# A change to a kernel

A Trainium2 kernel in Tile. Each change is traced through the code before it is run; then its result is given, and at the end why.

## The inputs

From the reference program:

~~~python
D_MODEL = 1024
BATCH = 1
SEQ = 512
DEPTH = 2
N_A_LAYERS = DEPTH // 2
N_B_LAYERS = DEPTH - N_A_LAYERS
SSM_EXPAND = 2
D_INNER = SSM_EXPAND * D_MODEL
SSM_HEAD_DIM = 64
SSM_HEADS = D_INNER // SSM_HEAD_DIM
SSM_GROUPS = 4
SSM_HEADS_PER_GROUP = SSM_HEADS // SSM_GROUPS
SSM_STATE = 128
SSM_CONV = 4
SSM_CHUNK = 128
SSM_CONV_DIM = D_INNER + 2 * SSM_GROUPS * SSM_STATE
SSM_IN_DIM = D_INNER + SSM_CONV_DIM + SSM_HEADS
ATT_HEAD_DIM = 64
ATT_HEADS = D_MODEL // (2 * ATT_HEAD_DIM)
ATT_V_DIM = 2 * ATT_HEAD_DIM
ATT_BLOCK = 128
K_DIM = ATT_HEADS * 2 * ATT_HEAD_DIM
V_TOTAL = ATT_HEADS * ATT_V_DIM
NUM_BUCKETS = 32
MAX_DISTANCE = 128
FFN_DIM = 256 * ((8 * D_MODEL // 3 + 255) // 256)
FFN_CONV = 3
EPS = 1e-6
kernel_name = 'yoco_mamba2_diffattn_convffn'
_drawn_inputs = setup_inputs
def setup_inputs(seed: int = 0) -> dict:
    key = jax.random.key(seed)
    ks = jax.random.split(key, 32)
    f32 = jnp.float32
    def nrm(k, shape, scale):
        return jax.random.normal(k, shape, f32) * scale
    def gain(k, shape):
        return 1.0 + 0.02 * jax.random.normal(k, shape, f32)
    na, nb = N_A_LAYERS, N_B_LAYERS
    dt = jnp.exp(jax.random.uniform(ks[6], (na, SSM_HEADS), f32)
                 * (math.log(0.1) - math.log(0.001)) + math.log(0.001))
    return {
        'x': nrm(ks[0], (BATCH, SEQ, D_MODEL), 1.0),
        'ssm_ln_g': gain(ks[1], (na, D_MODEL)),
        'ssm_in_w': nrm(ks[2], (na, D_MODEL, SSM_IN_DIM), D_MODEL ** -0.5),
        'ssm_conv_w': nrm(ks[3], (na, SSM_CONV, SSM_CONV_DIM), SSM_CONV ** -0.5),
        'ssm_conv_b': nrm(ks[4], (na, SSM_CONV_DIM), 0.02),
        'ssm_dt_bias': dt + jnp.log(-jnp.expm1(-dt)),
        'ssm_a_log': jnp.log(jax.random.uniform(ks[7], (na, SSM_HEADS), f32, 1.0, 16.0)),
        'ssm_d': gain(ks[8], (na, SSM_HEADS)),
        'ssm_norm_g': gain(ks[9], (na, D_INNER)),
        'ssm_out_w': nrm(ks[10], (na, D_INNER, D_MODEL), D_INNER ** -0.5),
        'kv_ln_g': gain(ks[11], (D_MODEL,)),
        'kv_w': nrm(ks[12], (D_MODEL, K_DIM + V_TOTAL), D_MODEL ** -0.5),
        'k_norm_g': gain(ks[13], (ATT_HEAD_DIM,)),
        'rel_bias': nrm(ks[14], (NUM_BUCKETS, ATT_HEADS), 0.5),
        'attn_ln_g': gain(ks[15], (nb, D_MODEL)),
        'q_w': nrm(ks[16], (nb, D_MODEL, K_DIM), D_MODEL ** -0.5),
        'q_norm_g': gain(ks[17], (nb, ATT_HEAD_DIM)),
        'lam_vecs': nrm(ks[18], (nb, 4, ATT_HEAD_DIM), 0.1),
        'subln_g': gain(ks[19], (nb, ATT_V_DIM)),
        'attn_out_w': nrm(ks[20], (nb, V_TOTAL, D_MODEL), V_TOTAL ** -0.5),
        'ffn_ln_g': gain(ks[21], (DEPTH, D_MODEL)),
        'ffn_up_w': nrm(ks[22], (DEPTH, D_MODEL, 2 * FFN_DIM), D_MODEL ** -0.5),
        'ffn_conv_w': nrm(ks[23], (DEPTH, FFN_CONV, 2 * FFN_DIM), FFN_CONV ** -0.5),
        'ffn_conv_b': nrm(ks[24], (DEPTH, 2 * FFN_DIM), 0.02),
        'ffn_down_w': nrm(ks[25], (DEPTH, FFN_DIM, D_MODEL), FFN_DIM ** -0.5),
    }
def setup_inputs(seed=0):
    import zlib
    import numpy as np
    out = dict(_drawn_inputs(seed))
    spreads = {}
    factors = {'ssm_d': 4.766,
     'ssm_norm_g': 3.038,
     'kv_ln_g': 4.692,
     'k_norm_g': 6.891,
     'attn_ln_g': 6.936,
     'q_norm_g': 6.978,
     'subln_g': 7.109,
     'ffn_ln_g': 3.266,
     'ffn_conv_b': 3.279}
    for name, (base, spread) in spreads.items():
        noise = np.random.default_rng([zlib.crc32(name.encode()), seed]).standard_normal(out[name].shape)
        drawn = base * np.exp(spread * noise) if base else spread * noise
        out[name] = jnp.asarray(drawn.astype(out[name].dtype))
    for name, factor in factors.items():
        out[name] = (out[name] * factor).astype(out[name].dtype)
    return out
~~~

## The kernel

This version passes the check below. Parts that the changes do not touch are left out, as marked.

~~~python
import math
from contextlib import ExitStack, nullcontext
import numpy as np
import concourse.bass as bass
from concourse import mybir
from concourse._compat import with_exitstack
F32 = mybir.dt.float32
F32R = mybir.dt.float32r
I32 = mybir.dt.int32
AF = mybir.ActivationFunctionType
ALU = mybir.AluOpType
AX = mybir.AxisListType
PSUM = bass.MemoryType.PSUM
DRAM = bass.MemoryType.DRAM
P = 128
T = 512
D = 1024
KB = D // P
NT = T // P
DI = 2048
NG = 4
NH = 32
HPG = 8
CONV_DIM = 3072
FFN = 2816
# ... lines 26 to 32 stand in the diff
LAM_INIT = 0.8 - 0.6 * math.exp(-0.3 * 1)
NBIAS = 640
@with_exitstack
def trunk_kernel(ctx: ExitStack, tc, x, ssm_ln_g, ssm_in_w, ssm_conv_w, ssm_conv_b, ssm_dt_bias,
                 ssm_a_log, ssm_d, ssm_norm_g, ssm_out_w, kv_ln_g, kv_w, k_norm_g, rel_bias,
                 attn_ln_g, q_w, q_norm_g, lam_vecs, subln_g, attn_out_w, ffn_ln_g, ffn_up_w,
                 ffn_conv_w, ffn_conv_b, ffn_down_w, out):
    nc = tc.nc
    act, dve, pool, pe, sync = nc.scalar, nc.vector, nc.gpsimd, nc.tensor, nc.sync
    cp = ctx.enter_context(tc.tile_pool(name="consts", bufs=1, side="right"))
    rp = ctx.enter_context(tc.tile_pool(name="residual", bufs=1, side="right"))
    wrp = ctx.enter_context(tc.tile_pool(name="raw", bufs=3, side="right"))
    gp = ctx.enter_context(tc.tile_pool(name="stream", bufs=1))
    wp = ctx.enter_context(tc.tile_pool(name="weights", bufs=3))
    pp = ctx.enter_context(tc.tile_pool(name="psum", bufs=4, space=PSUM))
    dp = ctx.enter_context(tc.tile_pool(name="scratch", bufs=1, space=DRAM))
    def mm_bank(name):
        return pp.tile([P, T], F32, tag="mm", name=name)
    def aux_bank(name):
        return pp.tile([P, T], F32, tag="aux", name=name)
    def w_cols(w, k0, nk, c0, ncol):
        return w[k0 * P:(k0 + nk) * P, c0:c0 + ncol].rearrange("(k p) c -> p k c", p=P), nk, ncol
    in_w, out_w = ssm_in_w[0], ssm_out_w[0]
    plan = []
    plan.append(("dt", *w_cols(in_w, 0, KB, DI + CONV_DIM, NH)))
    def in_chunk(col_block):
        return ("in%d" % col_block, *w_cols(in_w, 0, KB, col_block * P, P))
    def out_chunks(g):
        for c in range(4):
            plan.append(("out%d_%d" % (g, c), *w_cols(out_w, 4 * g, 4, c * 256, 256)))
    for g in range(NG):
        plan.append(in_chunk(32 + g))
        plan.append(in_chunk(36 + g))
        for b in range(4):
            plan.append(in_chunk(16 + 4 * g + b))
        for b in range(4):
            plan.append(in_chunk(4 * g + b))
        if g:
# ... lines 71 to 92 stand in the diff
    tok_plan("v0", kv_w, D, 32)
    tok_plan("k1", kv_w, 512, 32)
    tok_plan("q1", q_w[0], 512, 40)
    tok_plan("v1", kv_w, D + 512, 32)
    for i in range(2):
        for c in range(4):
            plan.append(("ao%d_%d" % (i, c), *w_cols(attn_out_w[0], 4 * i, 4, c * 256, 256)))
# ... lines 100 to 102 left out
    state = {"next": 0, "use": 0}
    pin = tc.keep_in_program_order
    class Weights:
        def __init__(self, i, behind=None):
            self.key, src, self.nk, self.ncol = plan[i][:4]
            self.gcol = plan[i][4] if len(plan[i]) > 4 else None
            self.n = self.nk * self.ncol
            self.raw = wrp.tile([P, 1024], F32, tag="raw", name="wr_" + self.key)
            if behind is not None:
                pin(act.activation(self.raw[:, 0:1], behind[:, 0:1], AF.Copy))
            sync.dma_start(self.cols(self.raw), src)
        def cols(self, t):
            return t[:, :self.n].rearrange("p (k c) -> p k c", k=self.nk)
        def high(self):
            self.wh = wp.tile([P, 1024], F32R, tag="wh", name="wh_" + self.key)
            self.wl = wp.tile([P, 1024], F32R, tag="wl", name="wl_" + self.key)
            return act.activation(self.wh[:, :self.n], self.raw[:, :self.n], AF.Copy)
        def halves(self):
            self.wh = wp.tile([P, 1024], F32R, tag="wh", name="wh_" + self.key)
            self.wl = wp.tile([P, 1024], F32R, tag="wl", name="wl_" + self.key)
            for i in range(2):
                h = slice(i * self.n // 2, (i + 1) * self.n // 2)
                pin(act.activation(self.wh[:, h], self.raw[:, h], AF.Copy))
        def low(self, eng=dve):
            ready.append((self.key, self.cols(self.wh), self.cols(self.wl)))
            return eng.tensor_tensor(out=self.wl[:, :self.n], in0=self.raw[:, :self.n],
                                     in1=self.wh[:, :self.n].bitcast(F32), op=ALU.subtract)
        def split(self):
            if self.gcol is None:
                self.high()
                self.low()
                return
            wh = self.wh = wp.tile([P, 1024], F32R, tag="wh", name="wh_" + self.key)
            wl = self.wl = wp.tile([P, 1024], F32R, tag="wl", name="wl_" + self.key)
            for k in range(self.nk):
                ks = slice(k * self.ncol, (k + 1) * self.ncol)
                g = c2[:, self.gcol + k:self.gcol + k + 1]
                act.activation(wh[:, ks], self.raw[:, ks], AF.Copy, scale=g)
                dve.scalar_tensor_tensor(out=wl[:, ks], in0=self.raw[:, ks], scalar=g,
                                         in1=wh[:, ks].bitcast(F32), op0=ALU.mult, op1=ALU.subtract)
            ready.append((self.key, self.cols(wh), self.cols(wl)))
        def both(self):
            self.w = wp.tile([P, 1024], F32R, tag="wh", name="w_" + self.key)
            wv = self.w[:, :2 * self.n].rearrange("p (k j c) -> p k j c", k=self.nk, j=2)
            pin(act.activation(wv[:, :, 0, :], self.cols(self.raw), AF.Copy))
            pin(dve.tensor_tensor(out=wv[:, :, 1, :], in0=self.cols(self.raw),
                                  in1=wv[:, :, 0, :].bitcast(F32), op=ALU.subtract))
            return wv
    pin = tc.keep_in_program_order
    def emit_chunk():
        i = state["next"]
# ... lines 154 to 160 stand in the diff
    def chunk(key):
        while state["next"] <= state["use"] + AHEAD and state["next"] < len(plan):
            emit_chunk()
        state["use"] += 1
        k, h, l = ready.pop(0)
        assert k == key, (k, key)
        return h, l
    def mm3(ps, wh, wl, xh, xl, start, stop):
        pe.matmul(ps, wh, xh, start=start, stop=False)
        pe.matmul(ps, wh, xl, start=False, stop=False)
        return pe.matmul(ps, wl, xh, start=False, stop=stop).ins
    def mm3_low_last(ps, wh, wl, xh, xl):
        pe.matmul(ps, wh, xh, start=True, stop=False)
        pe.matmul(ps, wl, xh, start=False, stop=False)
        pe.matmul(ps, wh, xl, start=False, stop=True)
# ... lines 176 to 186 left out
    g1 = cp.tile([P, KB], F32, name="g1")
    rs = cp.tile([P, NT], F32, name="rs")
    xTt = rp.tile([P, KB, T], F32, name="xT")
    xT = [xTt[:, k, :] for k in range(KB)]
    xgh = [gp.tile([P, T], F32R, name="xgh%d" % k) for k in range(KB)]
    xgl = [gp.tile([P, T], F32R, name="xgl%d" % k) for k in range(KB)]
# ... lines 193 to 198 left out
    bp = ctx.enter_context(tc.tile_pool(name="between", bufs=1, side="right"))
# ... lines 200 to 202 left out
    def param(dst, src, n):
        ps = aux_bank("pst")
        pe.transpose(ps[:, :n], src, ident[:n, :n])
        act.activation(dst, ps[:, :n], AF.Copy)
    def rsqrt(v, pl, name, shape, n):
# ... lines 208 to 214 left out
        for _ in range(3):
            dve.tensor_tensor(out=t, in0=v, in1=v, op=ALU.mult)
            dve.scalar_tensor_tensor(out=t, in0=t, scalar=-0.5, in1=m, op0=ALU.mult, op1=ALU.mult)
            last = dve.scalar_tensor_tensor(out=v, in0=t, scalar=1.5, in1=v, op0=ALU.add, op1=ALU.mult)
        return last.ins
    with tc.tile_pool(name="ph0", bufs=1) as p0:
        xt = [p0.tile([P, D], F32, name="xt%d" % b) for b in range(NT)]
        st0 = p0.tile([KB, P], F32, name="st0")
        st1 = p0.tile([120, P], F32, name="st1")
# ... lines 224 to 236 left out
        warm = aux_bank("warm")
        for _ in range(9):
            pin(pe.matmul(warm[:, :P], ones, ones, start=True, stop=True))
        sq = p0.tile([P, D], F32, name="xsq")
        def square(b):
            pin(act.activation(sq, xt[b], AF.Square, accum_out=rs[:, b:b + 1]))
        banks = {}
        order = (0, 2, 4, 6, 1, 3, 5, 7), (0, 2, 1, 3, 4, 6, 5, 7)
        def part(j, k):
            return banks[j, k // 2][:, (k % 2) * H:(k % 2 + 1) * H]
        def cols(j):
# ... lines 248 to 252 left out
        def low(j, k):
# ... lines 254 to 295 left out
        (wh, wl) = (c0.cols(c0.wh), c0.cols(c0.wl))
# ... lines 297 to 378 left out
        ps_b1 = mm_bank("ps_in36")
        (wh, wl) = (c1_.cols(c1_.wh), c1_.cols(c1_.wl))
        for k in range(KB):
            pin(pe.matmul(ps_b1, wh[:, k, :], xgh[k], start=k == 0, stop=False))
            pin(pe.matmul(ps_b1, wh[:, k, :], xgl[k], start=False, stop=False))
            b1_end = pin(pe.matmul(ps_b1, wl[:, k, :], xgh[k], start=False, stop=k == KB - 1))
        state["rs"] = rsqrt(rs, p0, "x", [P, NT], D)
        ps = aux_bank("pst")
# ... lines 387 to 395 left out
    def params_b():
# ... lines 397 to 404 left out
        dve.tensor_tensor(out=nlam[:, 1:2], in0=le[:, 1:2], in1=le[:, 0:1], op=ALU.subtract)
        dve.tensor_scalar(out=nlam[:, 1:2], in0=nlam[:, 1:2], scalar1=-LAM_INIT, scalar2=None, op0=ALU.add)
    def scaled(k, gcol):
        if gcol is None:
            act.activation(xgh[k], xT[k], AF.Copy)
            dve.tensor_tensor(out=xgl[k], in0=xT[k], in1=xgh[k].bitcast(F32), op=ALU.subtract)
            return
        g = c2[:, gcol + k:gcol + k + 1]
        act.activation(xgh[k], xT[k], AF.Copy, scale=g)
        dve.scalar_tensor_tensor(out=xgl[k], in0=xT[k], scalar=g, in1=xgh[k].bitcast(F32),
                                 op0=ALU.mult, op1=ALU.subtract)
    def rsqrt_act(v, pl, name, shape, n):
# ... lines 417 to 420 left out
        act.activation(v, v, AF.Exp, scale=-0.5)
# ... lines 422 to 424 left out
    def token_rsqrt(acc, pl, name, n):
        ps = aux_bank("tr_" + name)
        for b in range(NT):
            pe.transpose(ps[:, b * P:(b + 1) * P], acc[:, b * P:(b + 1) * P], ident)
# ... lines 429 to 432 left out
    def along_tokens(r, name):
        ps = aux_bank("al_" + name)
# ... lines 435 to 440 left out
    def lead_in(main, fill, num):
        left = True
        while left:
            next(main)
            for _ in range(num):
                left = left and next(fill, run) is not run
# ... lines 447 to 451 left out
                owed -= den
                next(fill, None)
        run(fill)
    def chain(*gens):
        for g in gens:
            yield from g
    class Norm:
# ... lines 459 to 471 stand in the diff
            act.activation(r, ps, AF.Copy)
            return r
        def col(self):
            return token_rsqrt(self.acc, self.pl, "n" + self.name, D)
    def add_to_stream(k, ps, gcol, norm):
        dve.tensor_tensor(out=xT[k], in0=ps, in1=xT[k], op=ALU.add)
        if norm is not None:
            scaled(k, gcol)
            norm.add(k)
    with tc.tile_pool(name="ssm_y", bufs=1) as yp, tc.tile_pool(name="ssm", bufs=1) as sp:
        def in_block(key):
            wh, wl = chunk(key)
            if key in ("in32", "in36"):
                return ps_b0 if key == "in32" else ps_b1
            ps = mm_bank("ps_" + key)
            for k in range(KB):
                state["last"] = mm3(ps, wh[:, k, :], wl[:, k, :], xgh[k], xgl[k], k == 0, k == KB - 1)
            return ps
        def conv_block(j, key, dst):
# ... lines 491 to 495 left out
            act.activation(tmp, u, AF.Identity, bias=c1[:, 96 + j:97 + j], scale=w(3))
# ... lines 497 to 501 left out
        with tc.issue_after(b1_end.ins):
            act.activation(rr[0], along_tokens(rs, "x"), AF.Copy)
        dtT = sp.tile([P, T], F32, tag="ctmp", name="dtT", bufs=2)[:2 * NH, :]
        act.activation(dtT, ps_dt[:2 * NH, :], AF.Copy)
        ps = aux_bank("ps_dtt")
# ... lines 507 to 512 left out
        s_, s2, po, A = [early[:, i * P:(i + 1) * P] for i in range(4)]
# ... lines 514 to 521 left out
        act.activation(s_, po, AF.Exp, scale=-1.0)
        dve.tensor_scalar(out=po, in0=s_, scalar1=2.0, scalar2=None, op0=ALU.add)
        dve.reciprocal(po, po)
        dve.tensor_tensor(out=s_, in0=s_, in1=po, op=ALU.mult)
        dve.tensor_tensor(out=s2, in0=s_, in1=s_, op=ALU.mult)
# ... lines 527 to 529 left out
        dve.scalar_tensor_tensor(out=po, in0=po, scalar=1.0, in1=s_, op0=ALU.add, op1=ALU.mult)
# ... lines 531 to 536 left out
        ps = aux_bank("ps_dec")
# ... lines 538 to 552 left out
        ps = aux_bank("ps_cum")
# ... lines 554 to 562 left out
        class Chunk:
# ... lines 564 to 650 left out
            def outputs(self):
                g, c, cs = self.g, self.c, self.cs
                ps = self.y
                for b in range(4):
                    x_ = self.xs[:, b, cs]
# ... lines 656 to 659 left out
        def out_proj(g, yh, yl, norm):
            for c in range(4):
                wh, wl = chunk("out%d_%d" % (g, c))
# ... lines 663 to 678 left out
        def z_steps(g, zs):
            for b in range(4):
                wh, wl = chunk("in%d" % (4 * g + b))
# ... lines 682 to 711 left out
        def woven(cs, g, zs):
# ... lines 713 to 723 left out
            with tc.manual_schedule(engines={mybir.EngineType.PE}):
                behind = 5 if g == 1 else 0
# ... lines 726 to 728 left out
        def normed(g, xs, rt):
            with tc.issue_after(state["last"]):
                r = along_tokens(rt, "g%d" % g)
            yh, yl = [], []
            for b in range(4):
                h = yp.tile([P, T], F32R, tag="yh", name="yh%d_%d" % (g, b), bufs=5)
                l = yp.tile([P, T], F32R, tag="yl", name="yl%d_%d" % (g, b), bufs=5)
                dve.scalar_tensor_tensor(out=xs[b], in0=xs[b], scalar=c2[:, 4 * g + b:4 * g + b + 1],
                                         in1=r, op0=ALU.mult, op1=ALU.mult)
                act.activation(h, xs[b], AF.Copy)
                dve.tensor_tensor(out=l, in0=xs[b], in1=h.bitcast(F32), op=ALU.subtract)
                yh.append(h)
                yl.append(l)
# ... lines 742 to 744 left out
        for g in range(NG):
# ... lines 746 to 767 left out
            acc = None
            for b in range(4):
                dve.tensor_tensor(out=xs[b], in0=xs[b], in1=zs[b], op=ALU.mult)
                sq = sp.tile([P, T], F32, tag="gsq", name="gsq%d_%d" % (g, b), bufs=2)
                act.activation(sq, xs[b], AF.Square)
                if b == 0:
                    acc = sq
                else:
                    a2 = sp.tile([P, T], F32, tag="gacc", name="gacc%d_%d" % (g, b), bufs=2)
                    (pool if b == 1 and g else dve).tensor_tensor(out=a2, in0=acc, in1=sq, op=ALU.add)
                    acc = a2
            factor = lambda: token_rsqrt(acc, sp, "g%d" % g, 512)
# ... lines 780 to 782 left out
            elif g < NG - 1:
# ... lines 784 to 795 left out
    def ffn(l, norm, bp, gnext, nnext):
        with tc.tile_pool(name="ffn_h%d" % l, bufs=1) as hp, tc.tile_pool(name="ffn%d" % l, bufs=1) as fp:
            rr = []
            def products(j, p, c=None):
                key = "%s%d_%d" % ("gu"[j], l, p)
                wh, wl = chunk(key)
                ps = mm_bank("ps_" + key)
                for k in range(KB):
                    last = mm3(ps, wh[:, k, :], wl[:, k, :], xgh[k], xgl[k], k == 0, k == KB - 1)
                    if c is not None and k == KB - 2:
                        with tc.issue_after(last):
                            rr.append(norm.row(c))
                return ps
            def taps(j, p, ps):
                key = "%s%d_%d" % ("gu"[j], l, p)
# ... lines 811 to 817 stand in the diff
                act.activation(v, u, AF.Identity, bias=col(3), scale=col(2))
                for s in range(1, 3):
                    dve.scalar_tensor_tensor(out=v[:, s:], in0=u[:, :T - s], scalar=col(2 - s),
                                             in1=v[:, s:], op0=ALU.mult, op1=ALU.add)
                return v
            if nnext is None:
                xr = fp.tile([P, NT, D], F32, name="xr")
            def residual(j):
                for b in range(2 * j, 2 * j + 2):
                    for c in range(2):
                        pt = aux_bank("xr%d_%d" % (b, c))
                        for m in range(4):
# ... lines 830 to 871 stand in the diff
                    sh = hp.tile([P, 7, 256], F32R, tag="sh", name="sh%d" % p, bufs=4)
                    sl = hp.tile([P, 7, 256], F32R, tag="sl", name="sl%d" % p, bufs=4)
                    sides.append((sh, sl, h))
                    parts = [(slice(0, 1), h[:, 0:1, :])]
                else:
# ... lines 877 to 883 stand in the diff
                    act.activation(sh[:, o], v, AF.Copy)
                    dve.tensor_tensor(out=sl[:, o], in0=v, in1=sh[:, o].bitcast(F32), op=ALU.subtract)
            def down_tokens(p0, n, sides, last):
                nq = n // 2
                side = {"1": 0, "2": 1, "4": 2, "5": 3, "6": 4, "7": 5, "3": 6}
                def products(m, bs, qs, pss, first=True, end=True, cols=slice(0, 512)):
                    for low in range(2):
                        for b in bs:
                            for q in qs:
                                h, w = (t[:, side[m], b * P:(b + 1) * P] for t in sides[q][:2])
                                if low:
                                    pe.matmul(pss[b], h, ws[q][1][:, cols], start=False, stop=end and q == qs[-1])
                                    continue
                                pe.matmul(pss[b], h, ws[q][0][:, cols], start=first and q == qs[0], stop=False)
                                pe.matmul(pss[b], w, ws[q][0][:, cols], start=False, stop=False)
                def add(t, v, op=ALU.add):
                    dve.tensor_tensor(out=t, in0=t, in1=v, op=op)
                def to(b, c, n=512):
                    return xr[:, b, c:c + n]
                def store(b, c, eng):
                    eng.dma_start(out[0, b * P:(b + 1) * P, c:c + 256], to(b, c, 256))
                def stores(bs, c):
# ... lines 906 to 917 stand in the diff
                        if not cut:
                            products(m, range(2), qs, pss, q0 == 0, qs[-1] == nq - 1)
                    if cut:
                        products(m, (0,), range(nq), pss)
                    for b in range(2):
                        r = run_sum[:, b, :]
                        if m == "1":
                            add(to(b, 0), pss[b])
                            act.activation(r, pss[b], AF.Copy)
                        elif m == "2":
                            add(to(b, 0), pss[b])
                        elif m == "5":
                            add(to(b, 512), pss[b])
                            add(to(2 + b, 512), pss[b])
                        elif m == "7":
                            seven = pss
                        elif m == "6":
                            add(r, pss[b])
                            add(to(b, 512), r, ALU.subtract)
                            add(r, seven[b])
                            add(to(2 + b, 512), r, ALU.subtract)
                            add(to(2 + b, 0), r)
                        elif m == "3":
                            add(to(b, 512), pss[b])
                        elif not (cut and b):
                            add(to(2 + b, 0), pss[b])
                    if last and m in "263":
                        stores((2, 3) if m == "6" else (0, 1), 0 if m == "2" else 512)
                    if cut:
                        stores((2,), 0)
                        products(m, (1,), range(nq - 1), pss)
                        add(to(3, 0), pss[1])
                        for j in range(2):
                            end = aux_bank("end%d" % j)[:, :256]
# ... lines 952 to 960 stand in the diff
                        ps.append(products(1, p, norm.col()))
                    ga = taps(0, p, ps[0])
                    act.activation(ga, ga, AF.Silu)
# ... lines 964 to 997 stand in the diff
    with tc.tile_pool(name="att_o", bufs=1) as op_, tc.tile_pool(name="att", bufs=1) as ap:
        rts = []
        late = []
        rb = ap.tile([AH, 32], F32, name="rb")
        bd = dp.tile([AH, NBIAS], F32, name="bd")
        pool.dma_start(rb, rel_bias.rearrange("b h -> h b"))
        hb = NBIAS // 2
        for i in range(2):
            bv = ap.tile([AH, hb], F32, tag="p1", name="bv%d" % i, bufs=3)
            if i == 0:
                pool.memset(bv[:, 0:P - 1], NEG)
            for b, a, e in _ranges():
                a, e = max(a - i * hb, 0), min(e - i * hb, hb)
                if a < e:
                    src = rb[:, 0:e - a] if b == 0 else rb[:, b:b + 1].to_broadcast([AH, e - a])
                    pool.tensor_copy(bv[:, a:e], src)
            pool.dma_start(bd[:, i * hb:(i + 1) * hb], bv)
        kT = [ap.tile([P, 4, T], F32, name="kT%d" % i) for i in range(2)]
        qT = [ap.tile([P, 4, T], F32, name="qT%d" % i) for i in range(2)]
# ... lines 1017 to 1040 stand in the diff
        def qk(key, dst, gcol, where):
            kn, ss = [], ap.tile([P, NT, 8], F32, tag="qss", name="ss" + key, bufs=2)
            def evac(b, ps, rt):
                t = ap.tile([P, T], F32, tag="kn", name="kn%s_%d" % (key, b), bufs=4)
                s = ap.tile([P, T], F32, tag="ksq", name="ksq%s_%d" % (key, b), bufs=1)
                act.activation(t, ps, AF.Copy, scale=rt[:, b:b + 1])
                act.activation(s, t, AF.Square)
                dve.reduce_sum(ss[:, b, :], s.rearrange("p (a q) -> p a q", a=8), axis=AX.X)
                kn.append(t)
# ... lines 1050 to 1055 left out
            def turned(bs):
                for b in bs:
                    ps = aux_bank("kt%s_%d" % (key, b))
                    for h in range(4):
                        pe.transpose(ps[:, h * P:(h + 1) * P], kn[b][:, h * P:(h + 1) * P], ident)
                    act.activation(dst[:, :, b * P:(b + 1) * P], ps.rearrange("p (h t) -> p h t", h=4),
                                   AF.Copy, scale=c2[:, gcol:gcol + 1])
            for at, bs in zip(where, ((0, 1), (2, 3))):
                late.append((at, lambda bs=bs: turned(bs)))
        def vproj(key, i):
            def evac(b, ps, rt):
                act.activation(vt[b][:, i * 512:(i + 1) * 512], ps, AF.Copy, scale=rt[:, b:b + 1])
# ... lines 1068 to 1070 left out
        class Unit:
            def __init__(self, h, part, st):
                self.h, self.part, self.st = h, part, st
                self.tag = "%d_%d" % (h, part)
# ... lines 1075 to 1077 left out
            def logits(self):
                h, tag, st = self.h, self.tag, self.st
                if self.part == 0:
                    st["tb"] = ap.tile([P, T], F32, tag="tb", name="tb%d" % h, bufs=2)
                    tr = ap.tile([P, T], F32, tag="tr", name="tr%d" % h, bufs=1)
                    sync.dma_start(tr, bass.AP(tensor=bd.tensor, offset=h * NBIAS, ap=[[1, P], [1, T]]))
                    dve.tensor_copy(st["tb"], tr[:, ::-1])
# ... lines 1085 to 1088 left out
                self.p = [ap.tile([P, T], F32, tag="p%d" % m, name="lg%s_%d" % (tag, m), bufs=3)
                          for m in range(2)]
                pss = [aux_bank("lg%s_%d" % (tag, m)) for m in range(2)]
                for j, i in enumerate(self.ii):
                    n = (i + 1) * P
                    c = slice(self.off[j], self.off[j] + n)
                    for m in range(2):
                        rows = slice(64 * m, 64 * (m + 1))
                        pe.matmul(pss[m][:, c], qT[i2][rows, h4, i * P:(i + 1) * P], kT[i2][rows, h4, :n],
                                  start=True, stop=True)
                for j, i in enumerate(self.ii):
                    n = (i + 1) * P
                    c = slice(self.off[j], self.off[j] + n)
                    for m in range(2):
                        dve.tensor_tensor_reduce(self.p[m][:, c], pss[m][:, c],
                                                 st["tb"][:, (3 - i) * P:], 1.0, -3.0e38,
# ... lines 1105 to 1112 left out
            def weigh(self):
# ... lines 1114 to 1119 left out
                for j, i in enumerate(self.ii):
                    c = slice(self.off[j], self.off[j] + (i + 1) * P)
# ... lines 1122 to 1131 left out
            def values(self):
                h = self.h
                if self.part == 0:
                    self.st["ot"] = ap.tile([P, NT, P], F32, tag="ot", name="ot%d" % h, bufs=2)
# ... lines 1136 to 1141 left out
                for j, i in enumerate(self.ii):
                    act.activation(self.st["ot"][:, i, :], ps[:, j * P:(j + 1) * P], AF.Copy,
                                   scale=self.rc[:, j, 0:1])
        def normed_out(h, st):
            ot = st["ot"]
            sq = ap.tile([P, T], F32, tag="ksq", name="osq%d" % h, bufs=1)
# ... lines 1148 to 1164 left out
        def attn_out(i, norm, ms):
            pss, ws = {}, {}
            def part(m, k):
# ... lines 1168 to 1172 left out
                cols = slice(m % 2 * P, (m % 2 + 1) * P)
# ... lines 1174 to 1183 left out
        def last_out(norm):
            w = chunk("ao1_0")
            pss = [mm_bank("ps_ao1_%d" % m) for m in range(2)]
            def part(m, ks):
                for k in ks:
                    cols = slice(m * P, (m + 1) * P)
# ... lines 1190 to 1199 left out
        with tc.manual_schedule(engines={mybir.EngineType.PE}):
# ... lines 1201 to 1205 left out
            for h in range(AH):
                st = {}
# ... lines 1208 to 1294 left out
def kernel(**inputs):
# ... lines 1296 to 1300 left out
    def add(name, a):
        arrays[name] = a
        args.append(nc.dram_tensor(name, a.shape, mybir.dt.from_np(a.dtype), kind="ExternalInput").ap())
    for name in _INS:
        add("in_%s_dram" % name, np.ascontiguousarray(inputs[name]))
    args.append(nc.dram_tensor("out_0_dram", (1, T, D), F32, kind="ExternalOutput").ap())
# ... lines 1307 to 1310 left out
~~~

## The check

Each version is built for the chip and then run in the instruction-level simulator with its race detector on. The run must end, and the outputs must be finite and agree with the reference within bounds. A version can fail by a data race, a semaphore race, a deadlock, NaN or inf, wrong values, a read of memory that it has not written, or a refusal by the build. The simulator fills memory that was never written with NaN and refuses most reads of bytes that still belong to an earlier tile. Tile gives a tile its slot at its first write; tiles of one tag take their slots in the order in which the code first writes them, while other ready work may be reordered; a deadlock over slots is found when the kernel is built. The race detector takes semaphore waits and drains, with what follows from them, as order. Queue order serves between TensorE's matmuls and transposes, except in the row-tile case below; on another engine it does not order a compute instruction's write after an earlier compute instruction's read, whatever the distance. It also counts as data races, when nothing orders them, two engines on one PSUM bank and 32-partition quadrant, reads included; two matmuls from different row tiles of one tiling mode into one bank and quadrant; and two Pool instructions in which different Q7 cores both read or both write the same 16 partitions, the cores being counted from each operand's start partition. A wait on an engine's compute instruction covers its earlier compute instructions. Most reads of SBUF or PSUM bytes last written under another tensor's name are refused, padding included.

## Change 1, to the kernel above

~~~diff
--- before.py
+++ after.py
@@ -26,7 +26,7 @@
 NPAIR = FFN // P
 HALF = 12
 PARTS_D = (0, 8), (8, 16), (16, 22)
-SEVEN = "1257634"
+SEVEN = "1257643", "1257634"
 AH = 8
 EPS = 1e-6
 NEG = -1.0e30
@@ -71,22 +71,19 @@
             out_chunks(g - 1)
     out_chunks(NG - 1)
     def ffn_plan(l):
-        for p0, p1 in PARTS_D if l else ((0, HALF), (HALF, NPAIR)):
+        for p0, p1 in PARTS_D:
             for p in range(p0, p1):
                 plan.append(("g%d_%d" % (l, p), *w_cols(ffn_up_w[l], 0, KB, p * P, P)))
                 plan.append(("u%d_%d" % (l, p), *w_cols(ffn_up_w[l], 0, KB, FFN + p * P, P)))
-            if l == 1:
-                for m in SEVEN:
-                    for q0 in range(0, (p1 - p0) // 2, 2):
-                        plan.append(("s%s_%d_%d" % (m, p0, q0), (m, p0, q0, min(2, (p1 - p0) // 2 - q0))))
-                continue
-            for c in range(4):
-                for k in range(p0, p1, 4):
-                    plan.append(("d%d_%d_%d" % (l, c, k),
-                                 *w_cols(ffn_down_w[l], k, min(4, p1 - k), c * 256, 256)))
+            nq = (p1 - p0) // 2
+            for m in SEVEN[l]:
+                for c in range(0, nq, 2) if l else range(2):
+                    plan.append(("s%d%s_%d_%d" % (l, m, p0, c), (l, m, p0, c, min(2, nq - c) if l else nq)))
     ffn_plan(0)
+    def tok_order(key):
+        return (2, 6, 0, 4) if key == "k0" else range(0, KB, 2)
     def tok_plan(key, w, c0, gcol):
-        for k in range(0, KB, 2):
+        for k in tok_order(key):
             plan.append(("%s_%d" % (key, k), *w_cols(w, k, 2, c0, 512), gcol + k))
     tok_plan("k0", kv_w, 0, 32)
     tok_plan("q0", q_w[0], 0, 40)
@@ -154,7 +151,7 @@
         if i < len(plan):
             state["next"] = i + 1
             if len(plan[i]) == 2:
-                state["combine"](plan[i][0], *plan[i][1])
+                state["combine"](plan[i][0], *plan[i][1][1:])
                 return
             with tc.issue_after(state["rs"]) if i < 5 else nullcontext():
                 Weights(i).split()
@@ -459,13 +456,15 @@
         def __init__(self, pl, name):
             self.pl, self.name = pl, name
             self.acc = pl.tile([P, T], F32, tag="nacc", name="nacc_" + name)
+            self.n = 0
         def add(self, k):
-            if k == 0:
+            self.n += 1
+            if self.n == 1:
                 act.activation(self.acc, xT[k], AF.Square)
                 return
             sq = self.pl.tile([P, T], F32, tag="nsq", name="nsq_%s%d" % (self.name, k), bufs=2)
             act.activation(sq, xT[k], AF.Square)
-            (dve if k == KB - 1 else pool).tensor_tensor(out=self.acc, in0=self.acc, in1=sq, op=ALU.add)
+            (dve if self.n == KB else pool).tensor_tensor(out=self.acc, in0=self.acc, in1=sq, op=ALU.add)
         def row(self, col):
             ps = along_tokens(col, "n" + self.name)
             r = self.pl.tile([P, T], F32, tag="nr", name="nr_" + self.name)
@@ -811,7 +810,7 @@
                 r = rr[0]
                 col = lambda t: cf[l][:, 88 * j + 22 * t + p:88 * j + 22 * t + p + 1]
                 u = fp.tile([P, T], F32, tag="u", name="u" + key, bufs=3)
-                v = fp.tile([P, T], F32, tag="v%d" % j, name="v" + key, bufs=3 if j or nnext is not None else 4)
+                v = fp.tile([P, T], F32, tag="v%d" % j, name="v" + key, bufs=3 if j else 4)
                 if nnext is None and key in ("g1_1", "u1_1"):
                     residual(j)
                 dve.tensor_tensor(out=u, in0=ps, in1=r, op=ALU.mult)
@@ -830,42 +829,52 @@
                             pe.transpose(pt[:, m * P:(m + 1) * P], xT[4 * c + m][:, b * P:(b + 1) * P], ident)
                         act.activation(xr[:, b, c * 512:(c + 1) * 512], pt, AF.Copy)
             raws = {}
-            def source(p0, q0, nq, j, i):
-                src = ffn_down_w[l][(p0 + 2 * q0) * P:(p0 + 2 * q0 + 2 * nq) * P, i * 512:(i + 1) * 512]
+            ncol = 512 if l else 256
+            def source(p0, c, nq, j, i):
+                p0, i = (p0 + 2 * c, i) if l else (p0, 2 * c + i)
+                src = ffn_down_w[l][p0 * P:(p0 + 2 * nq) * P, i * ncol:(i + 1) * ncol]
                 return src.rearrange("(k j p) c -> j p k c", j=2, p=P)[j]
             def view(t, nq):
-                return t[:, :nq * 512].rearrange("p (k c) -> p k c", k=nq)
-            def plus(t, p0, q0, nq, j, i):
-                pool.dma_start(view(t, nq), source(p0, q0, nq, j, i), accum_op=ALU.add)
+                return t[:, :nq * ncol].rearrange("p (k c) -> p k c", k=nq)
+            def plus(t, p0, c, nq, j, i):
+                pool.dma_start(view(t, nq), source(p0, c, nq, j, i), accum_op=ALU.add)
             def ahead(p0, n, behind):
-                for k, j, i in ("z", 0, 0), ("x", 0, 1), ("y", 1, 1):
-                    for q0 in range(0, n // 2, 2):
-                        c, nq = q0 // 2, min(2, n // 2 - q0)
-                        pool.tensor_copy(raws[k][c][:, 0:1], behind[:, 0:1])
-                        sync.dma_start(view(raws[k][c], nq), source(p0, q0, nq, j, i))
-            def combine(key, m, p0, q0, nq):
-                c, n = q0 // 2, nq * 512
-                if m == "2":
+                for k, j, i in (("z", 0, 0), ("x", 0, 1), ("y", 1, 1)) if l else (("x", 0, 0), ("z", 0, 1)):
+                    for c in range(0, n // 2, 2) if l else range(2):
+                        nq = min(2, n // 2 - c) if l else n // 2
+                        t = raws[k][c // 2 if l else c]
+                        pool.tensor_copy(t[:, 0:1], behind[:, 0:1])
+                        sync.dma_start(view(t, nq), source(p0, c, nq, j, i))
+                        if k == "z" and not l:
+                            plus(t, p0, c, nq, 1, 1)
+            def combine(key, m, p0, c, nq):
+                n = nq * ncol
+                if m == "2" or (m == "4" and not l):
                     t = wrp.tile([P, 1024], F32, tag="raw", name="wr_" + key)
-                    sync.dma_start(view(t, nq), source(p0, q0, nq, 1, 0))
+                    sync.dma_start(view(t, nq), source(p0, c, nq, 1, 0 if l or m == "2" else 1))
+                elif l:
+                    t = raws["x" if m == "7" else "y" if m == "3" else "z"][c // 2]
+                    if m == "7":
+                        dve.tensor_tensor(out=t[:, :n], in0=t[:, :n], in1=raws["y"][c // 2][:, :n], op=ALU.add)
                 else:
-                    t = raws["x" if m == "7" else "y" if m == "3" else "z"][c]
-                    if m == "7":
-                        dve.tensor_tensor(out=t[:, :n], in0=t[:, :n], in1=raws["y"][c][:, :n], op=ALU.add)
+                    t = raws["x" if m in "17" else "z"][c]
                 wh = wp.tile([P, 1024], F32R, tag="wh", name="wh_" + key)
                 wl = wp.tile([P, 1024], F32R, tag="wl", name="wl_" + key)
                 act.activation(wh[:, :n], t[:, :n], AF.Copy)
                 dve.tensor_tensor(out=wl[:, :n], in0=t[:, :n], in1=wh[:, :n].bitcast(F32), op=ALU.subtract)
                 ready.append((key, view(wh, nq), view(wl, nq)))
-                if m in "156":
-                    plus(t, p0, q0, nq, *{"1": (0, 1), "5": (1, 1), "6": (1, 0)}[m])
+                more = ({"1": (0, 1), "5": (1, 1), "6": (1, 0)} if l else {"1": (0, 1), "5": (0, 0), "6": (1, 0)}).get(m)
+                if more:
+                    plus(t, p0, c, nq, *more)
+            state["combine"] = combine
+            raws["z"] = [fp.tile([P, 1024], F32, name="wz%d_%d" % (l, c)) for c in range(2)]
             if nnext is None:
-                raws["z"] = [fp.tile([P, 1024], F32, name="wz%d" % c) for c in range(2)]
                 for i, k in enumerate("xy"):
                     raws[k] = [xTt[:, 4 * i + 2 * c:4 * i + 2 * c + 2, :].rearrange("p k t -> p (k t)")
                                for c in range(2)]
-                state["combine"] = combine
-                run_sum = fp.tile([P, 2, T], F32, name="run_sum")
+            else:
+                raws["x"] = [fp.tile([P, 1024], F32, name="wx%d_%d" % (l, c)) for c in range(2)]
+            run_sum = fp.tile([P, 2, T], F32, name="run_sum%d" % l)
             def operands(p, ga, sides):
                 h = ga.rearrange("p (i t) -> p i t", i=2)
                 if p % 2 == 0:
@@ -877,7 +886,9 @@
                     sh, sl, e = sides[-1]
                     s = fp.tile([P, 4, 256], F32, tag="sums", name="sums%d" % p, bufs=1)
                     for o, a, b, op in ((0, e[:, 1], h[:, 1], ALU.subtract), (1, s[:, 0], e[:, 0], ALU.subtract),
-                                        (2, e[:, 0], e[:, 1], ALU.subtract), (3, h[:, 0], s[:, 1], ALU.add)):
+                                        (2, e[:, 0], e[:, 1], ALU.subtract), (3, h[:, 0], s[:, 1], ALU.add)) if l else (
+                                       (0, e[:, 1], e[:, 0], ALU.subtract), (1, h[:, 1], s[:, 0], ALU.subtract),
+                                       (2, e[:, 1], h[:, 1], ALU.subtract), (3, h[:, 0], s[:, 1], ALU.subtract)):
                         dve.tensor_tensor(out=s[:, o], in0=a, in1=b, op=op)
                     parts = [(slice(3, 7), s), (slice(1, 3), h)]
                 for o, v in parts:
@@ -906,12 +917,12 @@
                     for b in bs:
                         for j in range(2):
                             store(b, c + 256 * j, sync if j else act)
-                for m in SEVEN:
+                for m in SEVEN[1]:
                     pss = [(aux_bank if m in "273" else mm_bank)("ps_s%s_%d_%d" % (m, p0, b)) for b in range(2)]
                     cut = last and m == "4"
                     ws = {}
                     for q0 in range(0, nq, 2):
-                        wh, wl = chunk("s%s_%d_%d" % (m, p0, q0))
+                        wh, wl = chunk("s1%s_%d_%d" % (m, p0, q0))
                         qs = range(q0, min(nq, q0 + 2))
                         for q in qs:
                             ws[q] = wh[:, q - q0, :], wl[:, q - q0, :]
@@ -952,9 +963,60 @@
                             products(m, (1,), [nq - 1], {1: end}, cols=slice(256 * j, 256 * (j + 1)))
                             add(to(3, 256 * j, 256), end)
                             store(3, 256 * j, act if j else sync)
-            for p0, p1 in PARTS_D if nnext is None else ((0, HALF), (HALF, NPAIR)):
-                last = p1 == NPAIR
-                hh, hl, sides = [], [], []
+            def down_features(p0, n, sides, last):
+                nq = n // 2
+                side = {"1": 0, "2": 1, "3": 2, "5": 3, "6": 4, "7": 5, "4": 6}
+                halves = lambda ps: ps.rearrange("p (a t) -> p a t", a=2)
+                def add(c, i, h, v, op=ALU.add):
+                    x_ = xTt[:, 4 * c + 2 * i:4 * c + 2 * i + 2, h * 256:(h + 1) * 256]
+                    dve.tensor_tensor(out=x_, in0=x_, in1=v, op=op)
+                def ended(c, i):
+                    if last:
+                        for k in range(4 * c + 2 * i, 4 * c + 2 * i + 2):
+                            scaled(k, gnext)
+                            nnext.add(k)
+                seven = [None] * 2
+                for m in SEVEN[0]:
+                    for c in range(2):
+                        wh, wl = chunk("s0%s_%d_%d" % (m, p0, c))
+                        ps = (aux_bank if m in "274" else mm_bank)("ps_s%s_%d_%d" % (m, p0, c))
+                        v = halves(ps)
+                        for b in range(2):
+                            for low in range(2):
+                                for q in range(nq):
+                                    h, w = (t[:, side[m], :] for t in sides[q][:2])
+                                    cols = slice(b * P, (b + 1) * P)
+                                    if low:
+                                        pe.matmul(v[:, b], wl[:, q, cols], h, start=False, stop=q == nq - 1)
+                                        continue
+                                    pe.matmul(v[:, b], wh[:, q, cols], h, start=q == 0, stop=False)
+                                    pe.matmul(v[:, b], wh[:, q, cols], w, start=False, stop=False)
+                        rs_ = run_sum[:, c, :]
+                        r = halves(rs_)
+                        if m == "1":
+                            add(c, 0, 0, v)
+                            act.activation(rs_, ps, AF.Copy, scale=-1.0)
+                        elif m == "2":
+                            add(c, 0, 0, v)
+                        elif m == "5":
+                            add(c, 0, 1, v, ALU.subtract)
+                            add(c, 1, 1, v)
+                        elif m == "7":
+                            seven[c] = ps
+                        elif m == "6":
+                            dve.tensor_tensor(out=rs_, in0=rs_, in1=ps, op=ALU.add)
+                            add(c, 0, 1, r, ALU.subtract)
+                            dve.tensor_tensor(out=rs_, in0=rs_, in1=seven[c], op=ALU.add)
+                            add(c, 1, 1, r)
+                            add(c, 1, 0, r)
+                        elif m == "4":
+                            add(c, 1, 0, v)
+                            ended(c, 1)
+                        else:
+                            add(c, 0, 1, v)
+                            ended(c, 0)
+            for p0, p1 in PARTS_D:
+                sides = []
                 for p in range(p0, p1):
                     ps = [products(0, p)]
                     if not rr:
@@ -964,34 +1026,11 @@
                     if len(ps) == 1:
                         ps.append(products(1, p))
                     up = taps(1, p, ps[1])
-                    if nnext is None:
-                        dve.tensor_tensor(out=ga, in0=ga, in1=up, op=ALU.mult)
-                        operands(p, ga, sides)
-                        if p == p0 + 2:
-                            ahead(p0, p1 - p0, ga)
-                        continue
-                    h = hp.tile([P, T], F32R, tag="hh", name="hh%d_%d" % (l, p), bufs=HALF + 1)
-                    w = hp.tile([P, T], F32R, tag="hl", name="hl%d_%d" % (l, p), bufs=HALF + 1)
                     dve.tensor_tensor(out=ga, in0=ga, in1=up, op=ALU.mult)
-                    act.activation(h, ga, AF.Copy)
-                    dve.tensor_tensor(out=w, in0=ga, in1=h.bitcast(F32), op=ALU.subtract)
-                    hh.append(h)
-                    hl.append(w)
-                n = p1 - p0
-                if nnext is None:
-                    down_tokens(p0, n, sides, last)
-                    continue
-                for c in range(4):
-                    pss = [mm_bank("ps_d%d_%d_%d" % (l, p0, 2 * c + i)) for i in range(2)]
-                    for k0 in range(0, n, 4):
-                        wh, wl = chunk("d%d_%d_%d" % (l, c, p0 + k0))
-                        for i in range(2):
-                            for k in range(k0, min(n, k0 + 4)):
-                                mm3(pss[i], wh[:, k - k0, i * P:(i + 1) * P],
-                                    wl[:, k - k0, i * P:(i + 1) * P], hh[k], hl[k], k == 0, k == n - 1)
-                    for i in range(2):
-                        m = 2 * c + i
-                        add_to_stream(m, pss[i], gnext, nnext if last else None)
+                    operands(p, ga, sides)
+                    if p == p0 + 2:
+                        ahead(p0, p1 - p0, ga)
+                (down_tokens if nnext is None else down_features)(p0, p1 - p0, sides, p1 == NPAIR)
     norm_kv = Norm(bp, "kv")
     ffn(0, norm, bp, None, norm_kv)
     norm1 = Norm(bp, "f1")
@@ -1017,24 +1056,25 @@
         vt = [ap.tile([P, D], F32, name="vt%d" % b) for b in range(NT)]
         def proj(key, evac):
             pss = [mm_bank("ps_%s_%d" % (key, b)) for b in range(NT)]
-            for k0 in range(0, KB, 2):
+            order = tok_order(key)
+            for k0 in order:
                 wh, wl = chunk("%s_%d" % (key, k0))
                 for b in range(NT):
                     ts = slice(b * P, (b + 1) * P)
                     for k in range(k0, k0 + 2):
-                        st, sp_ = k == 0, k == KB - 1
+                        st, sp_ = k == order[0], k == order[-1] + 1
                         pe.matmul(pss[b], xgh[k][:, ts], wh[:, k - k0, :], start=st, stop=False)
                         pe.matmul(pss[b], xgh[k][:, ts], wl[:, k - k0, :], start=False, stop=False)
                         pe.matmul(pss[b], xgl[k][:, ts], wh[:, k - k0, :], start=False, stop=sp_)
                     if late and late[0][0] == (k0, b):
                         late.pop(0)[1]()
                     if b % 2:
-                        if k0 == 0 and b == 3:
+                        if k0 == order[1] and b == 1:
                             if not rts:
                                 tc.keep_in_program_order(
                                     act.preload_act_table_set("natural_log_exp_and_others"))
                                 rts.append(norm_kv.col())
-                        if k0 + 2 == KB:
+                        if k0 == order[-1]:
                             for i in (b - 1, b):
                                 evac(i, pss[i], rts[0])
                         yield
~~~

### Trace

1. The hunks, in order.
 - `SEVEN` becomes two order strings.
 - `ffn_plan` uses three parts for both layers and "s" keys holding (l, m, p0, c, nq). `tok_order("k0")` is (2, 6, 0, 4).
 - `combine` gets `plan[i][1][1:]`.
 - `Norm.add` counts calls.
 - Tag "v0" has 4 bufs in layer 0 too.
 - `source`, `view`, `plus`, `ahead` and `combine` gain a layer-0 form. There are new tiles wz0_c, wx0_c and run_sum0.
 - `operands` has other sums for layer 0.
 - Keys in `down_tokens` are renamed.
 - `down_features` is new; the hh/hl tiles are removed.
 - `proj` takes its order, start/stop and `norm_kv.col()` position from `tok_order`.

2. Plan and keys. For layer 0, part (0, 8) gives nq = 4 and, per m, entries c = 0, 1, such as ("s01_0_0", (0, "1", 0, 0, 4)). The length is 2, so `combine(key, "1", 0, 0, 4)` is called. `down_features` asks `chunk("s0%s_%d_%d" % (m, p0, c))` with m outer and c inner, the same order. Part (16, 22) gives nq = 3. In layer 1, "s11_0_0" matches `"s1%s_%d_%d"`, and `SEVEN[1]` is the old string. The assert holds.

3. Is `state["combine"]` set, and `raws` filled, before the first "s0" chunk is emitted? Sixteen g/u entries precede it. `ahead` runs at p == p0 + 2, when about 6 of them have been used. The value of AHEAD is not printed, but three-slot weight pools suit a small one. In parts 1 and 2 `ahead` is again called after all earlier "s0" chunks were emitted and well before the next.

4. Shapes. `source(p0, c, nq, j, i)` with l = 0 takes rows p0·128 to (p0+8)·128 and columns (2c+i)·256, at most 1024. `[j]` leaves [128, 4, 256]. `view` gives 4·256 = 1024 columns, exactly the tile; the last part uses 768, and both `combine` copies stop at `:n`. No unwritten column is read.

5. The algebra. Write Wji for row parity j and column half i, and Hjt for hidden parity j and token half t. Slot 0 holds H00; slots 1 and 2 hold H10 and H11. The sums are s0 = H01−H00, s1 = H11−s0, s2 = H01−H11, s3 = H10−s1, in slots 3 to 6. `side` gives 1:H00, 2:H10, 3:H11, 5:s0, 6:s1, 7:s2, 4:s3. Weights: x starts as W00 for m=1, then `(0, 1)` makes it W00+W01 for m=7. z starts as W01+W11 for m=5, plus W00 for m=6, plus W10 for m=3. m=2 loads W10 and m=4 loads W11.

6. Do the signs close?
 - C(0,0) = q1+q2: both are added.
 - C(0,1): −q5, then −run with run = −q1+q6, then +q3. So q1−q6−q5+q3. Coefficient of W00: H00−s1−s0+H11; s1+s0 = H11, leaving H00, while q6 holds W00·s1. In full: H00 − s1 + H11, and s1 = H11−H01+H00, giving H01 (q5 has no W00). W10: H11. W01: −s1−s0+H11 = 0. W11: the same, 0. Correct.
 - C(1,1): q5 + (−q1+q6+q7). W00: −H00+s1+s2 = 0. W01: s0+s1+s2 = H11+s2 = H01. W11: s0+s1 = H11. Correct.
 - C(1,0): −q1+q6+q7+q4. W01: s1+s2 = H00. W11: s1+s3 = H10. W00: 0. Correct.

7. Where do the results land? `x_` is `xTt[:, 4c+2i:4c+2i+2, h·256:…]`, [128, 2, 256]. `v[:, b]` holds feature block b from weight columns b·128, matching block 4c+2i+b. run_sum viewed by `halves` has the same layout. Each tensor_tensor has one PSUM input at most (`seven[c]` or `ps`), so VectorE gets legal operands.

8. Two accumulation groups share one bank: `v[:, 0]` and `v[:, 1]`. Each opens with `start=q == 0`, which clears the written bits of the whole bank. In code order b=0 ends with `stop=q == nq - 1` before b=1 starts, and cleared bits leave data intact. Could the scheduler hoist b=1's first matmul, which needs only wh, above b=0's wl matmuls, which wait for VectorE? That would overwrite b=0's partial sum. Both belong to one tile and one bank, and bank-level tracking gives TensorE pairs in a bank queue order, so they keep program order. All operands span 128 rows, so no row-tile conflict arises. The suspicion closes, resting on that tracking.

9. PSUM slots. mm (4) takes m = 1, 5, 6, 3; aux (4) takes 2, 7, 4. `seven` holds two aux slots from m=7 until m=6. m=4 takes the slots of m=2, already added. No cycle.

10. SBUF. hp was 26·2048 = 53,248 bytes; it is now 8·7168 = 57,344, as in layer 1. The layer-0 fp pool has wz 8 KiB, wx 8 KiB, run_sum 4 KiB, sums 4 KiB and the fourth v0. Layer 1 has all of this except wx, and has xr of 16 KiB besides. Layer 0 is thus 8 KiB below layer 1, which fits beside the same outer pools.

11. DMA order in `ahead`. Pool writes column 0, sync overwrites the tile, then `plus` accumulates on the Pool queue. The Trainium skill's DMA page says an accumulate beside another access of the same bytes needs the earlier DMA's semaphore; all three name the same tile, so tracked write dependencies supply the wait. The `plus` after m=5 follows the reads by `act.activation(wh…)` and the wl subtract, and m=6 reads afterwards, all tracked.

12. sh/sl have 4 bufs, and a part has at most 4 pairs. The next part's first write comes after all matmuls of the former one in code order. v0 with 4 slots holds the even ga until the odd operands are formed.

13. Norm order. m=4 calls `ended(0, 1)` for blocks 2, 3 and `ended(1, 1)` for 6, 7; C(1,1) was finished at m=6. m=3 finishes 0, 1, then 4, 5. The first add (block 2) writes acc by Square; the eighth goes to VectorE. This matches (2, 6, 0, 4).

14. `proj("k0")`: start at k == 2, stop at k == 5 in the last chunk, and every k appears once. For other keys start is 0 and stop is 7. `norm_kv.col()` is called at chunk 6, b == 1, before evac at k0 == 4; acc's eight adds precede it in code and need nothing from these matmuls. So fixed TensorE order makes no cycle. `late` is filled in lines partly left out; the printed `turned` entries of k0 would run in later projections, whose order is unchanged.

15. Accuracy. Layer 0 now takes sums and cancellations through the three-product split. Layer 1 uses the same scheme, but layer 0's error also passes through attention with large gains. The rounding should stay small, though the bound is unseen.

16. Weighing. No fault was followed to a failure. The riskiest access is b=1's `start` matmul in the bank still accumulating b=0, closed by queue order within a tile's bank. Next is rounding through attention. The forecast is that the version should pass.

Verdict before the run: it passes the check (chance of passing: 80 in 100).

### Result

The version passed the check.

## Why change 1 passed

A near version read memory that it had not written, or went out of bounds:

~~~text
RuntimeError: Attempt to read data for sbuf tensor nacc_kv_3666 (id: 483) accessed memory that's potentially conflicting with
  - nacc_f0_476 (line 456, id: 64)
~~~

From that version to this one:

~~~diff
--- before.py
+++ after.py
@@ -81,6 +81,8 @@
                     plan.append(("s%d%s_%d_%d" % (l, m, p0, c), (l, m, p0, c, min(2, nq - c) if l else nq)))
     ffn_plan(0)
+    def tok_order(key):
+        return (2, 6, 0, 4) if key == "k0" else range(0, KB, 2)
     def tok_plan(key, w, c0, gcol):
-        for k in range(0, KB, 2):
+        for k in tok_order(key):
             plan.append(("%s_%d" % (key, k), *w_cols(w, k, 2, c0, 512), gcol + k))
     tok_plan("k0", kv_w, 0, 32)
@@ -455,11 +457,13 @@
             self.pl, self.name = pl, name
             self.acc = pl.tile([P, T], F32, tag="nacc", name="nacc_" + name)
+            self.n = 0
         def add(self, k):
-            if k == 0:
+            self.n += 1
+            if self.n == 1:
                 act.activation(self.acc, xT[k], AF.Square)
                 return
             sq = self.pl.tile([P, T], F32, tag="nsq", name="nsq_%s%d" % (self.name, k), bufs=2)
             act.activation(sq, xT[k], AF.Square)
-            (dve if k == KB - 1 else pool).tensor_tensor(out=self.acc, in0=self.acc, in1=sq, op=ALU.add)
+            (dve if self.n == KB else pool).tensor_tensor(out=self.acc, in0=self.acc, in1=sq, op=ALU.add)
         def row(self, col):
             ps = along_tokens(col, "n" + self.name)
@@ -1053,10 +1057,11 @@
         def proj(key, evac):
             pss = [mm_bank("ps_%s_%d" % (key, b)) for b in range(NT)]
-            for k0 in range(0, KB, 2):
+            order = tok_order(key)
+            for k0 in order:
                 wh, wl = chunk("%s_%d" % (key, k0))
                 for b in range(NT):
                     ts = slice(b * P, (b + 1) * P)
                     for k in range(k0, k0 + 2):
-                        st, sp_ = k == 0, k == KB - 1
+                        st, sp_ = k == order[0], k == order[-1] + 1
                         pe.matmul(pss[b], xgh[k][:, ts], wh[:, k - k0, :], start=st, stop=False)
                         pe.matmul(pss[b], xgh[k][:, ts], wl[:, k - k0, :], start=False, stop=False)
@@ -1065,10 +1070,10 @@
                         late.pop(0)[1]()
                     if b % 2:
-                        if k0 == 0 and b == 3:
+                        if k0 == order[1] and b == 1:
                             if not rts:
                                 tc.keep_in_program_order(
                                     act.preload_act_table_set("natural_log_exp_and_others"))
                                 rts.append(norm_kv.col())
-                        if k0 + 2 == KB:
+                        if k0 == order[-1]:
                             for i in (b - 1, b):
                                 evac(i, pss[i], rts[0])
~~~

The change makes `down_features` finish blocks out of index order. `SEVEN[0]` puts "4" before "3", and `ended(c, 1)` calls `nnext.add(k)` for k = 2, 3, then 6, 7. Blocks 0, 1, 4 and 5 come only at m = "3".

The accumulator needs its plain write on the first call, whichever k that is. `self.n += 1` with `if self.n == 1:` makes block 2's Square write `self.acc`; the later seven calls add to it.

The near version kept `if k == 0:`. There the first call, k = 2, went straight to `tensor_tensor(out=self.acc, in0=self.acc, in1=sq, op=ALU.add)`, which reads an accumulator not yet written under its name. The message fits: a read of `nacc_kv` meets bytes that `nacc_f0` held. The message does not name the instruction, but this add is the likely one. Had the read been allowed, the k = 0 Square would later have overwritten the sums of 2, 3, 6 and 7 (not run).

The deciding rule, that most reads of bytes last written under another tensor's name are refused, comes from the check and the message. The new `proj` order changes when matmuls consume the blocks; the refused read does not depend on it.

On a chip. No chip run of this version is shown, and a pass in the simulator leaves that open.

The trace in hindsight. The forecast was right. Step 13 decided it: it puts block 2 first and has its Square write acc.

Step 6 is false at "Coefficient of W00: H00−s1−s0+H11": q5 uses W01+W11, so the coefficient is H00−s1+H11 = H01, as that step's own next sentences reach. Its other sums recount correctly, as do the byte counts of step 10.

Step 3 rested on the unprinted AHEAD, step 8 on assumed program order of TensorE writes in one bank, step 10 on unprinted outer pools, step 14 on left-out lines about `late`, and step 15 on a guess about accuracy. The pass settles these doubts for the simulator, including the restarted group in one bank and the rounding bound.

To carry over. When a change reorders the calls that feed a running accumulator, check that the initialising write is tied to the first call made, not to a fixed index, and that no later call initialises it again.
